# A change to a kernel

A Trainium2 kernel in raw Bass. Each change is traced through the code before it is run; then its result is given, and at the end why.

## The inputs

From the reference program:

~~~python
D_MODEL = 1024
BATCH = 1
SEQ = 256
DEPTH = 2
CHUNK = 64
Q_BLOCK = 128
EPS = 1e-6
ML_HEADS = 4
ML_HD = 256
ML_W = ML_HEADS * ML_HD
ML_CONV = 4
GLA_HEADS = 4
GLA_DK = 64
GLA_DV = 128
GLA_WK = GLA_HEADS * GLA_DK
GLA_W = GLA_HEADS * GLA_DV
GLA_RANK = 16
GLA_TAU = 16.0
DSA_HEADS = 4
DSA_HD = 128
DSA_W = DSA_HEADS * DSA_HD
IDX_HEADS = 8
IDX_DIM = 64
TOPK_MAX = 256
REL_BUCKETS = 32
REL_MAX_DIST = 128
D_MIX = ML_W + GLA_W + DSA_W
COLUMN_LAYOUT = (
    ('ml_q', ML_W), ('ml_k', ML_W), ('ml_v', ML_W), ('ml_o', ML_W), ('ml_z', ML_W),
    ('ml_i', ML_HEADS), ('ml_f', ML_HEADS),
    ('gla_q', GLA_WK), ('gla_k', GLA_WK), ('gla_v', GLA_W), ('gla_a', GLA_RANK), ('gla_r', GLA_W),
    ('dsa_q', DSA_W), ('dsa_k', DSA_W), ('dsa_v', DSA_W), ('dsa_z', DSA_W),
    ('idx_q', IDX_HEADS * IDX_DIM), ('idx_k', IDX_DIM), ('idx_w', IDX_HEADS),
)
N_IN = sum(width for _, width in COLUMN_LAYOUT)
DEPTH_2 = 1
D_FF = 2816
A_HEADS = 8
A_HEAD_DIM = 64
def setup_inputs(seed=0):
    out = dict(first_inputs(seed))
    for name, value in second_inputs(seed + 1).items():
        if name != "x":
            out[name + "_2"] = value
    return out
def setup_inputs(seed=0):
    import zlib
    import numpy as np
    out = dict(_drawn_inputs(seed))
    spreads = {}
    factors = {'ml_conv_b': 6.504,
     'ml_b_i': 64.0,
     'ml_norm_g': 4.247,
     'gla_b_a': 8.0,
     'gla_norm_g': 6.184,
     'dsa_q_g': 8.0,
     'dsa_k_g': 8.0,
     'rel_bias': 3.843,
     'ffn1_norm_2': 3.202,
     'mix_norm_2': 3.166,
     'gmlp_ln_g_2': 8.0,
     'gmlp_ln_b_2': 51.002,
     'gmlp_b_s_2': 4.285,
     'b_gate_2': 8.0,
     'ffn2_norm_2': 3.488}
    for name, (base, spread) in spreads.items():
        noise = np.random.default_rng([zlib.crc32(name.encode()), seed]).standard_normal(out[name].shape)
        drawn = base * np.exp(spread * noise) if base else spread * noise
        out[name] = jnp.asarray(drawn.astype(out[name].dtype))
    for name, factor in factors.items():
        out[name] = (out[name] * factor).astype(out[name].dtype)
    return out
~~~

## The kernel

This version passes the check below. Parts that the changes do not touch are left out, as marked.

~~~python
from contextlib import ExitStack
import numpy as np
import concourse.bass as bass
from concourse import mybir
F32 = mybir.dt.float32
F32R = mybir.dt.float32r
I32 = mybir.dt.int32
ALU = mybir.AluOpType
ACT = mybir.ActivationFunctionType
AX_X = mybir.AxisListType.X
P = 128
D = 1024
T = 256
KT = D // P
LAYERS = 2
EPS = 1e-6
# ... lines 17 to 20 left out
R_MQ, R_MV, R_DZ, R_GR, R_MO, R_MZ, R_END = 18, 34, 38, 42, 46, 54, 62
DQ_SLOT = 6
MQ_SLOT = 26
GATED = R_END - R_DZ
# ... lines 25 to 31 stand in the diff
FFN_SLOTS = 3 * FFN_TILES
MIX_IN_SLOTS, GATE_SLOTS, BRANCH_SLOTS, MIX_OUT_SLOTS = 20, 16, 8, 8
FFN1_AT = LAYERS * LAYER_SLOTS
MIX_AT = FFN1_AT + FFN_SLOTS
BRANCH_AT = MIX_AT + MIX_IN_SLOTS + GATE_SLOTS
MIX_OUT_AT = BRANCH_AT + BRANCH_SLOTS
FFN2_AT = MIX_OUT_AT + MIX_OUT_SLOTS
TOTAL_SLOTS = FFN2_AT + FFN_SLOTS
# ... lines 40 to 59 left out
def on_vector(p):
    if p < 0:
        return p in (-RING, -RING + 1)
    if p < LAYER_SLOTS:
# ... lines 64 to 66 left out
            return p == 3
        return p >= 54 and p % 3 == 0
# ... lines 69 to 75 stand in the diff
C_SEL = C_LEV + (LEVELS - 1) * P
C_CAUS = C_SEL + 4 * P
C_END = C_CAUS + 3 * P
HOT = 384
YS = 4
V_G, V_MG, V_GG, V_DQ, V_DK, V_GAINS = 0, 8, 16, 20, 21, 22
V_CW, V_CB, V_GB, V_BI, V_BF, V_WA = 22, 86, 102, 104, 105, 106
V_END = V_WA + 256
U_F1, U_MIX, U_F2, U_FIN, U_GAINS, U_B = 0, 8, 16, 24, 32, 32
U_END = U_B + 16
# ... lines 86 to 92 stand in the diff
FINAL_AT = (LAYERS + 1) * (KT // 2)
class Steps:
# ... lines 95 to 100 left out
def build(nc, d, out):
    ctx = ExitStack()
    with ctx:
        def sb(name, shape, dt=F32):
            return ctx.enter_context(nc.sbuf_tensor(name, shape, dt))
# ... lines 106 to 109 left out
        const = sb("const", [P, C_END])
# ... lines 111 to 119 left out
        var = sb("var", [P, 1024])
# ... lines 121 to 142 left out
        mq = sb("mq", [P, 8, T])
        dec = sb("dec", [P, 4, 384])
# ... lines 145 to 151 stand in the diff
        scaled = ex[:, 2:4, :]
        sqs = y[:, 8:16, :].rearrange("p a t -> p (a t)")
        biasm = y[:, 8:14, :].rearrange("p a t -> p (a t)").rearrange("p (u n) -> p u n", u=3)
# ... lines 155 to 174 left out
        ps = [ctx.enter_context(nc.psum_tensor(f"ps{b}", [P, 512], F32)) for b in range(8)]
# ... lines 176 to 183 left out
        bias_rows = nc.dram_tensor("bias_rows", [4, P, HOT], F32)
        ident = const[:, C_ID:C_ID + P]
        ones = const[:, C_ONE:C_ONE + P]
        tri = const[:, C_TRI:C_TRI + P]
        names = """g_in const_in par_in par2_in rb_in bias_ps bias_sb bias_out bias_in pads hi y_hi y_lo x_f x_hi b_hi b_lo rest_in tap
        dve_steps act_steps pool_steps slots_used evac gated
        sq ssq var0 rms0 u_hi u_lo early xs_free sq_sum rms_last last_f x_g ffn_t ffn_u x_lo gatef gateln arow gateT gateT_ev iwT iwT_ev rows dec_d dec_e dec_m emr_in
# ... lines 191 to 197 stand in the diff
        slot_in = [sem(f"slot_in{s}") for s in range(RAW)]
        lo = [sem(f"lo{s}") for s in range(RAW)]
        x_in = [sem(f"x_in{c}") for c in range(N_UPDATES)]
        def both(r):
            return r.rearrange("p (o t) -> p o t", o=1).broadcast_to((P, 2, T))
        block = ctx.enter_context(nc.Block())
        @block.sync
        def _(sp):
            def fetch(g, slot):
                p = g % LAYER_SLOTS
                if g < FFN1_AT and DQ_SLOT <= p < DQ_SLOT + 8:
                    first, q = slot - (p - DQ_SLOT) % 4, (p - DQ_SLOT) % 4
                    src = d["w"][first:first + 4, :, 2 * P * q:2 * P * (q + 1)].rearrange("j p n -> p j n")
                    sp.dma_start(raw[:, g % RAW, :].rearrange("p (j n) -> p j n", j=4), src)\
                        .then_inc(slot_in[g % RAW], 16)
                else:
                    sp.dma_start(raw[:, g % RAW, :], d["w"][slot]).then_inc(slot_in[g % RAW], 16)
            fetch(0, 0)
            fetch(1, 1)
            for c in range(1, N_UPDATES):
                sp.dma_start(x[:, 2 * c:2 * c + 2, :], d["x"][:, 2 * c:2 * c + 2, :]).then_inc(x_in[c], 16)
            for a in (0, 32):
                sp.dma_start(rb[a:a + 32, :], d["rel"]).then_inc(S["rb_in"], 16)
                sp.dma_start(hot[a:a + 32, :], d["hot"]).then_inc(S["rb_in"], 16)
            for g in range(2, RAW):
                fetch(g, g)
            sp.dma_start(const[:, C_LEV:], d["const"][:, C_LEV:]).then_inc(S["rest_in"], 16)
            sp.dma_start(par2[:], d["par2"]).then_inc(S["par2_in"], 16)
            def stored_at(g):
                if g < FFN1_AT:
                    p = g % LAYER_SLOTS
                    return g + 4 if 50 <= p < 54 else g - 4 if 54 <= p < 58 else g
                for at in (FFN1_AT, FFN2_AT):
# ... lines 231 to 246 stand in the diff
                if k < KT - 2:
                    sp.wait_ge(S["x_f"], FINAL_AT + k // 2 + 1)
                    if k == KT - 4:
                        sp.wait_ge(S["last_f"], 1)
                else:
                    sp.wait_ge(S["last_f"], 2)
                sp.dma_start(out[:, k:k + 2, :], xn[:, k:k + 2, :]).then_inc(S["stored"], 16)
            sp.wait_ge(S["stored"], 16 * (KT // 2))
        @block.gpsimd
        def _(pool):
            def split(p, reg=0, per=0):
                g = p + RING
                if not on_vector(p):
                    pool.wait_ge(S["hi"], reg * per + (g + 1))
                    for a in range(0, SLOT, SLOT // 4):
                        part = slice(a, a + SLOT // 4)
# ... lines 263 to 269 stand in the diff
            pool.tensor_copy(hot_r, hot)
# ... lines 271 to 279 left out
            for it in range(LAYERS):
# ... lines 281 to 285 left out
                def level_keys(lv):
                    pool.wait_ge(S["lev_e"], it * LEVELS + lv)
                    if lv >= 2:
                        pool.wait_ge(S["lev_ps"], it * (LEVELS + 1) + lv - 1)
                    n = 1 << lv
                    def first(ap):
# ... lines 292 to 295 left out
                jobs = {31: [(decay_mask, 0)], 33: [(decay_mask, 1)], 35: [(decay_mask, 2)],
# ... lines 297 to 299 left out
                def clear_rows():
                    pool.wait_ge(S["slots_used"], it * LAYER_SLOTS + 1)
                    pool.memset(rows_r.bitcast(F32), 0.0).then_inc(S["rows_hi"], 1)
                jobs[0] = [(clear_rows,)]
                for p in range(IN_SLOTS):
                    for job, *which in jobs.get(p, ()):
                        job(*which)
                    split(p, it, LAYER_SLOTS)
                for i in range(OUT_SLOTS):
                    split(IN_SLOTS + i, it, LAYER_SLOTS)
            def ffn(at):
                for p in range(at, at + FFN_SLOTS):
                    if p + RING < TOTAL_SLOTS:
# ... lines 313 to 326 stand in the diff
            pool.tensor_tensor(xn[:, KT - 3, :], xn[:, KT - 3, :], rms[:, 0:T], ALU.mult).then_inc(S["last_f"], 1)
# ... lines 328 to 330 left out
        def _(act):
# ... lines 332 to 337 left out
            def inverse_root(n, v, r, ready, count, done):
                act.wait_ge(ready, count)
                step(act.activation(r, v, ACT.Ln))
                act.activation(r, r, ACT.Exp, scale=-0.5).then_inc(done, 1)
# ... lines 342 to 344 left out
            def split(p, reg=0, per=0):
                g = p + RING
                if p >= 0:
                    act.wait_ge(S["slots_used"], reg * per + (p + 1))
                act.wait_ge(slot_in[g % RAW], reg * (16 * per // RAW) + 16 * (g // RAW + 1))
                act.activation(ring[:, g % RING, 0, :], raw[:, g % RAW, :], ACT.Copy).then_inc(S["hi"], 1)
# ... lines 351 to 380 left out
            act.dma_start(const[:, 0:C_LEV], d["const"][:, 0:C_LEV]).then_inc(S["const_in"], 16)
# ... lines 382 to 386 left out
            for h in range(4):
                act.wait_ge(S["bias_ps"], h + 1)
                act.activation(relu4[:, h, :], ps[4 + h][:, 0:HOT], ACT.Copy, scale=-1.0).then_inc(S["bias_sb"], 1)
            act.wait_ge(S["bias_sb"], 4)
            act.dma_start(bias_rows.ap().rearrange("h p n -> p h n"), relu4).then_inc(S["bias_out"], 16)
            for p in range(-RING + 4, 0):
                split(p)
            for it in range(LAYERS):
                act.wait_ge(S["par_in"], it * 16 + 16)
                def row_results():
# ... lines 397 to 400 left out
                    act.activation(iwr[0:8, :], rows[96:104, :], ACT.Copy).then_inc(S["evac"], 1)
# ... lines 402 to 404 left out
                def evacuate(r):
                    act.wait_ge(S["slots_used"], it * LAYER_SLOTS + slots_until(r))
                    src = ps[r % 4]
# ... lines 408 to 417 left out
                    elif r < R_MV:
# ... lines 419 to 421 left out
                        ins = act.activation(ca[:, m % 2, :], src[:, 0:T], ACT.Identity,
                                             scale=par[:, V_CW + 4 * m + 3:V_CW + 4 * m + 4],
                                             bias=par[:, V_CB + m:V_CB + m + 1])
# ... lines 425 to 439 left out
                def gate_softplus():
                    act.wait_ge(S["gatef"], it + 1)
                    step(act.activation(gate[0:4, G_E, :], gate[0:4, G_E, :], ACT.Exp, scale=-1.0))
                    act.activation(gate[0:4, G_E, :], gate[0:4, G_E, :], ACT.Ln, bias=1.0).then_inc(S["gateln"], 1)
# ... lines 444 to 453 left out
                def forget_softplus():
                    act.wait_ge(S["gl_abs"], it + 1)
                    step(act.activation(gs[:, 1, :], gs[:, 1, :], ACT.Exp, scale=-1.0))
                    act.activation(gs[:, 1, :], gs[:, 1, :], ACT.Ln, bias=1.0).then_inc(S["gl_ln"], 1)
                def decay_top(h):
                    act.wait_ge(S["rows"], it * 4 + h + 1)
                    act.activation(emr[:, h, :], ps[6 + h % 2][:, T:2 * T], ACT.Exp, scale=-1.0).then_inc(S["emr_in"], 1)
                def decay(h):
                    act.wait_ge(S["dec_d"], it * 4 + h + 1)
                    act.activation(dec[:, h, :], dec[:, h, :], ACT.Exp, scale=-1.0).then_inc(S["dec_e"], 1)
                def level_exp(lv):
                    act.wait_ge(S["lev_d"], it * LEVELS + lv)
                    if lv >= 2:
                        act.wait_ge(S["lev_k"], it * LEVELS + lv - 1)
                    n, half = 1 << lv, 1 << (lv - 1)
                    dst = gs[:, 2, :].rearrange("p (m n) -> p m n", n=n)
                    src = gs[:, 1, :].rearrange("p (m n) -> p m n", n=n)
# ... lines 471 to 473 left out
                def across():
                    act.wait_ge(S["lev_ps"], it * (LEVELS + 1) + LEVELS + 1)
                    for e in range(2):
                        act.activation(gax[:, e, :, :].rearrange("p a t -> p (a t)"), ps[6 + e][:, 0:T],
                                       ACT.Copy).then_inc(S["levx_ev"], 1)
                def dsa_square(w, tt):
# ... lines 480 to 489 left out
                def dsa_across(w, c):
# ... lines 491 to 502 left out
                def gla_square():
                    act.wait_ge(S["dl"], it * 3 + 3)
                    act.wait_ge(S["gout_ev"], it * 2 + 2)
                    act.activation(sqs[:, 0:1024], y[:, 0:4, :].rearrange("p a t -> p (a t)"), ACT.Square)\
                        .then_inc(S["gsq"], 1)
                def ml_square(g):
                    act.wait_ge(S["gated"], it * GATED + (R_MO - R_DZ + 4 * g + 4))
                    act.activation(mq[:, 4 * g:4 * g + 4, :].rearrange("p a t -> p (a t)"),
                                   y[:, 8 + 4 * g:12 + 4 * g, :].rearrange("p a t -> p (a t)"), ACT.Square)\
                        .then_inc(S["hsq"], 1)
                def dsa_root(w):
                    inverse_root(it, dvar_ps(w), qf[:, 8 * w:8 * w + 8], S["dvar"], it * 2 + 2 - w,
                                 S["drms"])
# ... lines 516 to 521 stand in the diff
                        n = P if u == 0 else T
                        c = q if u == 0 else 2 + 2 * u + q
                        ins = act.activation(lg[:, u, q * n:(q + 1) * n], lg[:, u, q * n:(q + 1) * n], ACT.Exp, scale=-1.0,
                                             bias=lmin[:, c:c + 1], accum_out=lsum[:, c:c + 1])
                    ins.then_inc(S["dl_e"], 1)
                def dsa_turned(u):
                    act.wait_ge(S["dT"], it * 3 + u + 1)
                    act.activation(pT[:, u, :], ps[4 + u % 2][:, :], ACT.Copy).then_inc(S["dT_ev"], 1)
                def dsa_out(g):
                    act.wait_ge(S["dpv"], it * 2 + g + 1)
                    act.activation(y[:, 4 + 2 * g:6 + 2 * g, :].rearrange("p a t -> p (a t)"), ps[4 + g][:, :],
                                   ACT.Copy, scale=0.5).then_inc(S["dpv_ev"], 1)
                def gla_outs():
                    act.wait_ge(S["gout"], it + 1)
                    for c in range(2):
                        act.activation(y[:, 2 * c:2 * c + 2, :].rearrange("p a t -> p (a t)"), ps[6 + c][:, :],
                                       ACT.Copy).then_inc(S["gout_ev"], 1)
                def gla_root():
                    log_and_exp()
                    inverse_root(it, var[:, :], rms[:, :], S["gvar"], it + 1, S["grms"])
                def silu_tanh(m):
                    act.wait_ge(S["conv_out"], it * 16 + m + 1)
                    act.activation(ps[(R_MQ + m) % 4][:, T:2 * T], ca[:, m % 2, :], ACT.Tanh, scale=0.5)\
                        .then_inc(S["conv_e"], 1)
                def y_tile(i):
                    act.wait_ge(S["gated"], it * GATED + (i + 5 if i < 4 else i - 3 if i < 8 else i + 9))
# ... lines 548 to 561 stand in the diff
                jobs = {8: [(index_relu, 0)], 9: [(index_relu, 1), (forget_gate,)],
                        10: [(index_relu, 2), (forget_softplus,)], 11: [(index_relu, 3)],
# ... lines 564 to 570 stand in the diff
                        29: [(dsa_turned, 0)], 30: [(dsa_turned, 1)], 31: [(dsa_turned, 2), (gla_root,)],
                        33: [(dsa_out, 0)], 35: [(dsa_out, 1)],
                        50: [(load_parameters,)], 60: [(y_tile, 0)], 61: [(y_tile, 1)], 62: [(y_tile, 2)], 63: [(y_tile, 3)],
                        65: [(ml_root, 0)], 69: [(ml_root, 1)]}
                for lv in range(1, LEVELS + 1):
                    jobs.setdefault(16 + lv, []).insert(0, (level_exp, lv))
                jobs[9].append((rows_hi,))
# ... lines 578 to 585 stand in the diff
                factor(it)
                split(1, it, LAYER_SLOTS)
                row_results()
                split(2, it, LAYER_SLOTS)
                split(3, it, LAYER_SLOTS)
                norm(it, gains, V_G, it * LAYER_SLOTS + EARLY)
                gate_softplus()
                split(4, it, LAYER_SLOTS)
                split(5, it, LAYER_SLOTS)
                for r in range(1, EARLY):
                    early_result(r)
                for p in range(EARLY, IN_SLOTS):
                    for r in results_at(p):
                        evacuate(r)
                    if 0 < p - MQ_SLOT <= 16:
                        silu_tanh(p - MQ_SLOT - 1)
# ... lines 602 to 609 stand in the diff
                    if i + YS < OUT_SLOTS:
                        y_tile(i + YS)
                early(it + 1, par, V_G)
                squares(it + 1)
                for p in range(LAYER_SLOTS - 2, LAYER_SLOTS):
                    split(p, it, LAYER_SLOTS)
            act.wait_ge(S["x_new"], (LAYERS + 1) * N_UPDATES)
            act.dma_start(dec[:, :, :].rearrange("p a n -> p (a n)")[:, 0:1024], d["wT"]).then_inc(S["wT_in"], 16)
            act.dma_start(qe[:, :, :, :].rearrange("p a b t -> p (a b t)"), d["ln"]).then_inc(S["ln_in"], 16)
            act.dma_start(gat4[:, 0, :, :], d["bs"]).then_inc(S["ln_in"], 16)
            def ffn(at, n, h_done, last):
# ... lines 621 to 624 left out
                def product_hi(f):
                    act.wait_ge(S["ffn_h"], h_done + f + 1)
                    act.activation(ys[:, f % YS, 0, :], ca[:, f % 2, :], ACT.Copy).then_inc(S["y_hi"], 1)
# ... lines 628 to 659 left out
            def m_evacuate(r):
                done = MIX_AT + (r + 1 if r < 8 else 12 if r < 10 else 16 if r < 12 else r + 5)
                act.wait_ge(S["slots_used"], done)
                src = ps[r % 4]
# ... lines 664 to 669 left out
                else:
                    c, dst = r - 16, mq if r < 24 else dqk
                    ins = act.activation(dst[:, c % 8, :], src[:, 0:T], ACT.Tanh, scale=0.5,
                                         bias=gains2[:, U_B + c:U_B + c + 1])
                ins.then_inc(S["evac"], 1)
            def softmax_exp(h):
                act.wait_ge(S["a_max"], h + 1)
                for a, b, c in ((0, P, 2 * (h % 2)), (P, 3 * P, 2 * (h % 2) + 1)):
                    ins = act.activation(lg[:, h % 2, a:b], lg[:, h % 2, a:b], ACT.Exp, scale=-1.0,
                                         bias=lmin[:, c:c + 1], accum_out=lsum[:, c:c + 1])
                ins.then_inc(S["a_e"], 1)
            def turned(h):
# ... lines 682 to 684 left out
                act.activation(pml[:, h % 2, :], ps[7][:, 0:384], ACT.Copy).then_inc(S["a_T_ev"], 1)
# ... lines 686 to 689 left out
            def gelu_tanh(c):
                act.wait_ge(S["ge_t"], c + 1)
                act.activation(gs[:, c % 2, :], gs[:, c % 2, :], ACT.Tanh, scale=GELU_B).then_inc(S["ge_e"], 1)
# ... lines 693 to 755 left out
        def _(dve):
            step = Steps(dve, S["dve_steps"])
            tt, ts, stt = dve.tensor_tensor, dve.tensor_scalar, dve.scalar_tensor_tensor
            def flat(ap):
                return ap.rearrange("p a t -> p (a t)")
# ... lines 761 to 764 left out
            def mean_square(dst, src, n, done):
                ts(dst, src, 1.0 / n, EPS, ALU.mult, ALU.add).then_inc(done, 1)
            def split(p, reg=0, per=0):
                g = p + RING
                if on_vector(p):
                    dve.wait_ge(S["hi"], reg * per + (g + 1))
                    tt(ring[:, g % RING, 1, :], raw[:, g % RAW, :], ring[:, g % RING, 0, :].bitcast(F32),
                       ALU.subtract).then_inc(lo[g % RAW], 1)
# ... lines 773 to 845 left out
            for it in range(LAYERS):
# ... lines 847 to 860 left out
                def gate_scan():
# ... lines 862 to 870 left out
                    tt(gate[0:4, G_FM, :], gate[0:4, G_CUM, :], gate[0:4, G_M, :], ALU.add).then_inc(S["arow"], 1)
# ... lines 872 to 881 left out
                def index_sum(p):
                    for e in range(2):
                        h = 2 * p + e
                        dve.wait_ge(S["idx_relu"], it * 8 + h + 1)
                        for k, (a, b) in enumerate(((0, P), (P, 3 * P))):
                            src, w = ps[4 + e][:, a:b], iw[:, k, h:h + 1]
# ... lines 888 to 896 left out
                def forget_abs():
                    dve.wait_ge(S["gl_x"], it + 1)
                    stt(gs[:, 1, :], gs[:, 0, :], -1.0, gs[:, 0, :], ALU.mult, ALU.max).then_inc(S["gl_abs"], 1)
# ... lines 900 to 910 left out
                def top(rounds):
# ... lines 912 to 916 left out
                def penalty():
# ... lines 918 to 923 left out
                def dsa_mean(w):
                    dve.wait_ge(S["dsq"], it * 4 + 4 - 2 * w)
                    evacuated(R_GK if w else R_GV)
                    mean_square(dvar_ps(w), kf[:, 8 * w:8 * w + 8], P, S["dvar"])
                def dsa_factors(w):
# ... lines 929 to 940 left out
                def level_distance(lv):
# ... lines 942 to 944 left out
                    if lv >= 3:
                        dve.wait_ge(S["lev_ps"], it * (LEVELS + 1) + (lv - 1))
# ... lines 947 to 949 left out
                def level_queries(lv):
                    if lv == LEVELS:
                        dve.wait_ge(S["lev_ps"], it * (LEVELS + 1) + LEVELS)
                    dve.wait_ge(S["lev_e"], it * LEVELS + lv)
                    n = 1 << lv
                    def second(ap):
                        return ap.rearrange("p (m n) -> p m n", n=n)[:, :, n // 2:]
                    tt(second(flat(qe[:, lv % 2, :, :])), second(flat(gq[:, :, :])), second(gs[:, 2, :]),
                       ALU.mult).then_inc(S["lev_q"], 1)
                def level_take(lv):
                    if lv == 0:
                        dve.wait_ge(S["lev_ps"], it * (LEVELS + 1) + 1)
                    n, half = (1 << lv, (1 << lv) // 2) if lv else (P, 0)
                    m = ident if lv == 0 else const[:, C_LEV + (lv - 1) * P:C_LEV + lv * P]
                    m = m.rearrange("p (o m n) -> p o m n", o=1, n=n)[:, :, :, half:]\
                        .broadcast_to((P, 4, P // n, n - half))
                    for e in range(2):
                        src = ps[6 + e][:, :].rearrange("p (a m n) -> p a m n", a=4, n=n)[:, :, :, half:]
                        dst = gat4[:, e, :, :].rearrange("p a (m n) -> p a m n", n=n)[:, :, :, half:]
                        if lv == 0:
                            ins = tt(dst, src, m, ALU.mult)
                        else:
# ... lines 972 to 981 stand in the diff
                    nh, n = (4, P) if u == 0 else (2, T)
                    pen = score[:, 0:P] if u == 0 else score[:, P:3 * P]
                    for q in range(nh):
                        at = slice(q * n, (q + 1) * n)
                        f = q if u == 0 else 4 + 2 * (u - 1) + q
                        ins = stt(lg[:, u, at], ps[4 + u % 2][:, at], qf[:, f:f + 1], biasm[:, u, at],
                                  ALU.mult, ALU.add)
# ... lines 989 to 993 left out
                    dve.tensor_reduce(lmin[:, c:c + nh], L, AX_X, ALU.min).then_inc(S["dl_max"], 1)
                def dsa_scale(u):
                    dve.wait_ge(S["dl_e"], it * 3 + u + 1)
                    nh, n = (4, P) if u == 0 else (2, T)
# ... lines 998 to 1006 left out
                def gla_norm(c):
# ... lines 1008 to 1013 left out
                def convolve(m):
# ... lines 1015 to 1018 left out
                    for j in range(3):
                        late = 3 - j
# ... lines 1021 to 1029 left out
                    ins.then_inc(S["conv_out"], 1)
                def conv_silu(m):
                    dve.wait_ge(S["conv_e"], it * 16 + m + 1)
                    dst = mq[:, m, :] if m < 8 else mk[:, m - 8, :]
                    stt(dst, ps[(R_MQ + m) % 4][:, T:2 * T], 1.0, ca[:, m % 2, :], ALU.add, ALU.mult).then_inc(S["mqk_in"], 1)
                def ml_weight(h):
                    dve.wait_ge(S["ms"], it * 4 + h + 1)
# ... lines 1037 to 1052 stand in the diff
                    for i in range(4):
                        k = 4 * g + i
                        ins = stt(y[:, 8 + k, :], y[:, 8 + k, :], gains[:, V_MG + k:V_MG + k + 1],
                                  rms[:, i // 2 * T:(i // 2 + 1) * T], ALU.mult, ALU.mult)
                    step(ins)
                def output_gate(r):
                    evacuated(r)
                    if r == R_DZ:
                        dve.wait_ge(S["dpv_ev"], it * 2 + 2)
# ... lines 1062 to 1068 stand in the diff
                        step(stt(up, e, 1.0, ps[r % 4][:, 0:T], ALU.add, ALU.mult))
                        ins = tt(y[:, i, :], y[:, i, :], up, ALU.mult)
                    ins.then_inc(S["gated"], 1)
                def y_tile(i):
                    split_y(y[:, i, :], i % YS, it * OUT_SLOTS + (i + 1))
                jobs = {8: [(index_columns,), (index_sum, 0)], 9: [(index_sum, 1)],
                        10: [(forget_abs,), (rows_lo,), (index_sum, 2)],
# ... lines 1076 to 1095 stand in the diff
                        times_factor(rows[0:104, :], 0, 1.0)
# ... lines 1097 to 1191 left out
            def softmax(h):
# ... lines 1193 to 1198 left out
            def softmax_scale(h):
# ... lines 1200 to 1205 left out
            def gelu_in(c):
                dve.wait_ge(S["evac"], LAYERS * R_END + (12 if c < 2 else 16))
                src = gv[:, c, :] if c < 2 else flat(y[:, 2 * c - 4:2 * c - 2, :])
# ... lines 1209 to 1211 left out
                tt(t, t, src, ALU.mult).then_inc(S["ge_t"], 1)
            def gelu_out(c):
                dve.wait_ge(S["ge_e"], c + 1)
                src = gv[:, c, :] if c < 2 else flat(y[:, 2 * c - 4:2 * c - 2, :])
# ... lines 1216 to 1227 left out
            def layer_factor():
# ... lines 1229 to 1232 left out
            def layer_norm(c):
# ... lines 1234 to 1238 left out
                tt(gv[:, c, :], gv[:, c, :], ln[:, 512:1024], ALU.add).then_inc(S["vln"], 1)
            def spatial(pr):
                dve.wait_ge(S["sg"], pr + 1)
                src = ps[4 + pr][:, 0:T].rearrange("p (c i) -> p c i", c=2)
                b = gat4[:, 0, pr, :].rearrange("p (o i) -> p o i", o=1).broadcast_to((P, 2, P))
                dst = ps[4 + pr][:, T:2 * T]
                step(tt(dst.rearrange("p (c i) -> p c i", c=2), src, b, ALU.add))
                stt(dst, y[:, pr, :], 0.5, dst, ALU.mult, ALU.mult).then_inc(S["sg_done"], 1)
# ... lines 1247 to 1250 left out
            jobs2 = {8: [(softmax, 0), (softmax, 1)], 11: [(softmax_scale, 0), (softmax_scale, 1)],
                     12: [(softmax, 2)], 14: [(softmax_scale, 2), (softmax, 3)],
# ... lines 1253 to 1260 stand in the diff
                jobs2.setdefault(p, []).append((branch_lo, k))
            def early_result(r):
                dve.wait_ge(S["slots_used"], MIX_AT + r + 1)
# ... lines 1264 to 1283 left out
            def merge(n):
                dve.wait_ge(S["slots_used"], BRANCH_AT + n + 1)
# ... lines 1286 to 1288 left out
                tt(mq[:, n, :], a, dqk[:, n, :], ALU.add).then_inc(S["merged"], 1)
# ... lines 1290 to 1312 left out
        def _(pe):
            mm = pe.matmul
# ... lines 1315 to 1333 left out
            def around_squares(bank, slot, n):
                tile_product(bank, 0, slot, xs_part, range(KT // 2), final=False)
                sum_squares(n)
                tile_product(bank, 0, slot, xs_part, range(KT // 2, KT), first=False).then_inc(S["slots_used"], 1)
# ... lines 1338 to 1410 left out
            for it in range(LAYERS):
# ... lines 1412 to 1464 left out
                def dsa_across(w, c):
# ... lines 1466 to 1479 left out
                def level(lv):
# ... lines 1481 to 1501 left out
                    last.then_inc(S["lev_ps"], 1)
                def gla_out():
                    pe.wait_ge(S["levx_ev"], it * 2 + 2)
                    pe.wait_ge(S["lev_ev"], it * LEVELS + LEVELS)
# ... lines 1506 to 1520 left out
                def dsa_logits(u):
                    if u == 0:
                        pe.wait_ge(S["dqk_in"], it * 4 + 4)
                    if u == 1:
                        pe.wait_ge(S["lev_d"], it * LEVELS + LEVELS)
# ... lines 1526 to 1556 left out
                def ml_scores(h):
                    if h == 0:
                        pe.wait_ge(S["gvar"], it + 1)
                    else:
                        pe.wait_ge(S["mp"], it * 4 + h)
                    pe.wait_ge(S["mqk_in"], it * 16 + 16)
# ... lines 1563 to 1565 left out
                    for c in range(2):
                        last = mm(ps[6][:, T:3 * P], mk[:, 2 * h + c, P:T], mq[:, 2 * h + c, P:T],
                                  start=(c == 0), stop=(c == 1))
                    last.then_inc(S["ms"], 1)
                def ml_values(h):
                    pe.wait_ge(S["mp"], it * 4 + h + 1)
                    if h % 2 == 0:
                        evacuated(R_MV + 1 + h)
# ... lines 1574 to 1581 stand in the diff
                        mm(o, lhs(0), pml[:, h % 2, 0:T], start=True, stop=False)
                        last = mm(o[:, P:T], lhs(1), pml[:, h % 2, T:3 * P], start=False, stop=True)
                    last.then_inc(S["mnum"], 1)
                def ml_squares(g):
                    pe.wait_ge(S["hsq"], it * 2 + g + 1)
                    if g:
                        pe.wait_ge(S["hvar"], it * 2 + 1)
# ... lines 1589 to 1592 left out
                    last.then_inc(S["hssq"], 1)
                jobs = {8: [(index_columns,), (index_logits, 0)],
# ... lines 1595 to 1607 left out
                for p in range(IN_SLOTS):
# ... lines 1609 to 1619 left out
                    else:
# ... lines 1621 to 1633 left out
                        if r == 1:
                            arrived(0)
                            first_two((0, 0), (1, 1), xs_part, early_ready(it),
                                      lambda: pe.wait_ge(S["hi"], it * LAYER_SLOTS + 2), lambda: arrived(1), it == 0)
# ... lines 1638 to 1641 left out
                pe.wait_ge(S["hvar"], it * 2 + 2)
# ... lines 1643 to 1648 left out
            def ffn(at, n, h_done, y_done):
# ... lines 1650 to 1655 left out
                for f in range(2, FFN_TILES):
                    slot = at + 4 + 3 * (f - 2)
                    if f == 2:
                        pe.wait_ge(S["ffn_t"], h_done + 1)
                    else:
# ... lines 1661 to 1667 stand in the diff
                        pe.wait_ge(S["ffn_u"], h_done + 1)
                    tile_product(2 * (f % 2) + 1, 0, slot + 1, xs_part).then_inc(S["slots_used"], 1)
# ... lines 1670 to 1698 left out
            def values2(h):
# ... lines 1700 to 1706 left out
                mm(o, dv[:, 0, v], pml[:, h % 2, 0:T], start=True, stop=False)
                mm(o[:, P:T], dv[:, 1, v], pml[:, h % 2, T:3 * P], start=False, stop=True)\
# ... lines 1709 to 1715 stand in the diff
                if pr == 2:
                    pe.wait_ge(S["a_pv_ev"], 4)
                for e in range(2):
                    g = 2 * pr + e
                    for c in range(2):
                        last = mm(ps[4 + pr][64 * e:64 * e + 64, c * P:(c + 1) * P],
                                  gv[:, c, g * 64:g * 64 + 64], wT[:, g, :], start=True, stop=True)
# ... lines 1723 to 1801 left out
    for lv in range(1, LEVELS):
# ... lines 1803 to 1851 left out
    both = in_tiles(np.concatenate([a["w_branch_attn_2"][0], a["w_branch_gmlp_2"][0]], 0))
# ... lines 1853 to 1887 left out
~~~

## The check

Each version is built for the chip and then run in the instruction-level simulator with its race detector on. The run must end, and the outputs must be finite and agree with the reference within bounds. A version can fail by a data race, a semaphore race, a deadlock, NaN or inf, wrong values, a read of memory that it has not written, or a refusal by the build. The simulator fills memory that was never written with NaN and refuses most reads of bytes that still belong to an earlier tile. The race detector takes semaphore waits and drains, with what follows from them, as order. Queue order serves between TensorE's matmuls and transposes, except in the row-tile case below; on another engine it does not order a compute instruction's write after an earlier compute instruction's read, whatever the distance. It also counts as data races, when nothing orders them, two engines on one PSUM bank and 32-partition quadrant, reads included; two matmuls from different row tiles of one tiling mode into one bank and quadrant; and two Pool instructions in which different Q7 cores both read or both write the same 16 partitions, the cores being counted from each operand's start partition. A wait on an engine's compute instruction covers its earlier compute instructions. Most reads of SBUF or PSUM bytes last written under another tensor's name are refused, padding included.

## Change 1, to the kernel above

~~~diff
--- before.py
+++ after.py
@@ -25,7 +25,6 @@
 IN_SLOTS, OUT_SLOTS = 74, 16
 EARLY, M_EARLY = 6, 8
 AWAKE = 5
-BIAS_AT = 28
 PAUSE = 4
 LAYER_SLOTS = IN_SLOTS + OUT_SLOTS
 FFN_TILES = 2816 // P
@@ -69,7 +68,7 @@
     if FFN1_AT <= p < MIX_AT or p >= FFN2_AT:
         f = p - FFN1_AT if p < MIX_AT else p - FFN2_AT
         return f % 2 == 1 and f < FFN_SLOTS - 4
-    return p % 3 == 0 and p >= MIX_AT + 5 and p != BRANCH_AT + 6
+    return p % 3 == 0 and p >= MIX_AT + 9 and p != BRANCH_AT + 6
 LEVELS = 8
 C_ID, C_ONE, C_TRI = 0, P, 2 * P
 C_LEV = 3 * P
@@ -86,7 +85,6 @@
 NEG = -1e30
 BARRED, TAKEN = -1e38, -3e38
 TOPK = 64
-DEN_MAX, TINY = 1e18, 1e-18
 GELU_A, GELU_B = 0.044715, 0.7978845608028654
 N_UPDATES = 4
 FINAL = LAYERS + 3
@@ -145,7 +143,6 @@
         emr = sb("emr", [P, 4, T])
         pml = sb("pml", [P, 2, 384])
         rden = sb("rden", [P, T])
-        tiny = sb("tiny", [P, 1])
         y = sb("y", [P, 16, T])
         xn = y[:, 0:8, :]
         rows = mq[:, 6, :]
@@ -191,7 +188,7 @@
         gl_ps gl_x gl_abs gl_ln gl_cum lev_d lev_e lev_q lev_k lev_ps lev_ev levx_ev
         gout gout_ev gsq gssq gvar grms idx_ps idx_relu idx_used pen
         dsq dvar drms k_scaled q_fac tokT dqk_in rows_hi rows_lo bias_r pick_in dl_ps dl dl_max dl_e dl_p dT dT_ev dpv dpv_ev
-        conv_out conv_e mqk_in ms mp mnum num_ev den den_sq hsq hssq hvar hrms
+        conv_out conv_e mqk_in ms mp mnum hj hsq hssq hvar hrms
         sum_out x_new ffn_e ffn_h a_ps a_max a_e a_p a_T a_T_ev a_pv a_pv_ev
         at_done wT_in wT_cut ln_in ge_t ge_e ge_done ln_v ln_r vln sg sg_done mo_e merged stored""".split()
         S = {n: sem(n) for n in names}
@@ -231,16 +228,7 @@
                     if at + 4 <= g < at + FFN_SLOTS - 2:
                         return g + (1, 1, -2)[(g - at - 4) % 3]
                 return g
-            def load_bias(it):
-                sp.wait_ge(S["bias_out"], 16)
-                sp.wait_ge(S["dvar"], it * 2 + 1)
-                for u, (h0, nh, n, first) in enumerate(((0, 4, P, T - 1), (0, 2, T, P - 1), (2, 2, T, P - 1))):
-                    src = bass.AP(bias_rows, h0 * P * HOT + first, [[HOT - 1, P], [P * HOT, nh], [1, n]])
-                    sp.dma_start(biasm[:, u, :].rearrange("p (h n) -> p h n", h=nh), src)\
-                        .then_inc(S["bias_in"], 16)
             for g in range(RAW, TOTAL_SLOTS):
-                if g in (BIAS_AT, LAYER_SLOTS + BIAS_AT):
-                    load_bias(g // LAYER_SLOTS)
                 sp.wait_ge(lo[g % RAW], g // RAW)
                 fetch(g, stored_at(g))
             for k in range(0, KT, 2):
@@ -263,7 +251,6 @@
                         last = pool.tensor_tensor(ring[:, g % RING, 1, part], raw[:, g % RAW, part],
                                                   ring[:, g % RING, 0, part].bitcast(F32), ALU.subtract)
                     last.then_inc(lo[g % RAW], 1)
-            pool.memset(tiny[:], TINY)
             pool.memset(ke[:, :, :, :].rearrange("p b a t -> p (b a t)"), 0.0).then_inc(S["pads"], 1)
             pool.memset(pick[:, :, :].rearrange("p h n -> p (h n)").bitcast(F32), 0.0).then_inc(S["pads"], 1)
             pool.wait_ge(S["rb_in"], 64)
@@ -313,14 +300,15 @@
                         split(p)
             ffn(FFN1_AT)
             pool.wait_ge(S["par2_in"], 16)
+            for p in range(MIX_AT, MIX_AT + 12):
+                split(p)
+            pool.wait_ge(S["wT_in"], 16)
             wT = dec[:, :, :].rearrange("p a n -> p (a n)")[:, 0:1024].rearrange("p (g i) -> p g i", g=8)
-            for p in range(MIX_AT, FFN2_AT):
+            for g in range(8):
+                last = pool.tensor_tensor(wT[:, g, :], wT[:, g, :], tri, ALU.mult)
+            last.then_inc(S["wT_cut"], 1)
+            for p in range(MIX_AT + 12, FFN2_AT):
                 split(p)
-                g = p - MIX_AT - 14
-                if g == 0:
-                    pool.wait_ge(S["wT_in"], 16)
-                if 0 <= g < 8:
-                    pool.tensor_tensor(wT[:, g, :], wT[:, g, :], tri, ALU.mult).then_inc(S["wT_cut"], 1)
             ffn(FFN2_AT)
             pool.wait_ge(S["x_g"], 3)
             pool.wait_ge(S["rms_last"], 1)
@@ -516,6 +504,12 @@
                 def load_parameters():
                     act.wait_ge(S["mqk_in"], it * 16 + 16)
                     act.dma_start(par[:], d["par"][it + 1]).then_inc(S["par_in"], 16)
+                def load_bias():
+                    act.wait_ge(S["bias_out"], 16)
+                    for u, (h0, nh, n, first) in enumerate(((0, 4, P, T - 1), (0, 2, T, P - 1), (2, 2, T, P - 1))):
+                        src = bass.AP(bias_rows, h0 * P * HOT + first, [[HOT - 1, P], [P * HOT, nh], [1, n]])
+                        act.dma_start(biasm[:, u, :].rearrange("p (h n) -> p h n", h=nh), src)\
+                            .then_inc(S["bias_in"], 16)
                 def dsa_exp(u):
                     act.wait_ge(S["dl_max"], it * 3 + u + 1)
                     for q in range(4 if u == 0 else 2):
@@ -548,14 +542,6 @@
                     if i >= YS:
                         act.wait_ge(S["slots_used"], it * LAYER_SLOTS + (IN_SLOTS + i - YS + 1))
                     act.activation(ys[:, i % YS, 0, :], y[:, i, :], ACT.Copy).then_inc(S["y_hi"], 1)
-                def ml_numerator(h):
-                    act.wait_ge(S["mnum"], it * 4 + h + 1)
-                    act.activation(y[:, 8 + 2 * h:10 + 2 * h, :].rearrange("p a t -> p (a t)"), ps[4][:, :],
-                                   ACT.Copy).then_inc(S["num_ev"], 1)
-                def den_square():
-                    act.wait_ge(S["den"], it * 4 + 4)
-                    e = emr[:, :, :].rearrange("p h t -> p (h t)")
-                    act.activation(e, e, ACT.Square, scale=EPS ** 0.5, bias=tiny[:, 0:1]).then_inc(S["den_sq"], 1)
                 def ml_root(g):
                     log_and_exp()
                     inverse_root(it, var[:, 0:512], rms[:, 0:512], S["hvar"], it * 2 + g + 1, S["hrms"])
@@ -564,7 +550,7 @@
                         12: [(decay_top, 0)], 13: [(decay_top, 1)], 14: [(decay_top, 2), (decay, 0), (dsa_square, 1, 0)],
                         15: [(dsa_across, 0, 0), (decay_top, 3), (decay, 1), (dsa_square, 1, 1)], 16: [(decay, 2)],
                         17: [(dsa_across, 0, 1), (decay, 3), (dsa_root, 1)], 18: [(dsa_square, 0, 0)],
-                        20: [(dsa_across, 1, 0)], 21: [(dsa_square, 0, 1)],
+                        19: [(load_bias,)], 20: [(dsa_across, 1, 0)], 21: [(dsa_square, 0, 1)],
                         22: [(dsa_across, 1, 1)], 23: [(dsa_root, 0)],
                         25: [(dsa_exp, 0)],
                         26: [(dsa_exp, 1), (across,)], 28: [(gla_outs,), (dsa_exp, 2)],
@@ -578,8 +564,6 @@
                 jobs[28].append((gla_square,))
                 jobs[62].append((ml_square, 0))
                 jobs[66] = [(ml_square, 1)]
-                late = {46: [(ml_numerator, 0)], 48: [(ml_numerator, 1)], 51: [(ml_numerator, 2)],
-                        53: [(ml_numerator, 3)], 57: [(den_square,)]}
                 if it:
                     log_and_exp()
                 split(0, it, LAYER_SLOTS)
@@ -602,8 +586,6 @@
                     for job, *which in jobs.get(p, ()):
                         job(*which)
                     split(p, it, LAYER_SLOTS)
-                    for job, *which in late.get(p, ()):
-                        job(*which)
                 for i in range(OUT_SLOTS):
                     if i < OUT_SLOTS - 2:
                         split(IN_SLOTS + i, it, LAYER_SLOTS)
@@ -972,10 +954,10 @@
                             ins = dve.copy_predicated(dst, m.bitcast(I32), src)
                     ins.then_inc(S["lev_ev"], 1)
                 def level(lv):
+                    level_take(lv)
                     level_queries(lv + 1)
                     if lv + 2 <= LEVELS:
                         level_distance(lv + 2)
-                    level_take(lv)
                 def dsa_logit(u):
                     dve.wait_ge(S["bias_in"], it * 48 + 48)
                     dve.wait_ge(S["dl_ps"], it * 3 + u + 1)
@@ -1037,16 +1019,17 @@
                     dve.wait_ge(S["dec_m"], it * 4 + h + 1)
                     stt(pml[:, h % 2, :], ps[6][:, 0:384], 1.0 / 64, dec[:, h, :], ALU.mult, ALU.mult)\
                         .then_inc(S["mp"], 1)
-                def ml_denominator(h):
+                def ml_divide(h):
                     dve.wait_ge(S["mnum"], it * 4 + h + 1)
-                    e = emr[:, h, :]
-                    step(stt(e, e, DEN_MAX, ps[5][:, 0:T], ALU.min, ALU.max))
-                    stt(e, ps[5][:, 0:T], -1.0, e, ALU.mult, ALU.max).then_inc(S["den"], 1)
+                    step(stt(rden[:], ps[5][:, 0:T], -1.0, emr[:, h, :], ALU.mult, ALU.max))
+                    step(tt(rden[:], ps[5][:, 0:T], rden[:], ALU.max))
+                    step(dve.reciprocal(rden[:], rden[:]))
+                    r = rden[:].rearrange("p (o t) -> p o t", o=1).broadcast_to((P, 2, T))
+                    tt(y[:, 8 + 2 * h:10 + 2 * h, :], ps[4][:, :].rearrange("p (a t) -> p a t", a=2), r, ALU.mult)\
+                        .then_inc(S["hj"], 1)
                 def ml_mean(g):
                     dve.wait_ge(S["hssq"], it * 2 + g + 1)
-                    dve.wait_ge(S["den_sq"], it + 1)
-                    stt(var[:, 0:512], ps[7][:, :], 1.0 / (4 * 2 * P), flat(emr[:, 2 * g:2 * g + 2, :]),
-                        ALU.mult, ALU.add).then_inc(S["hvar"], 1)
+                    mean_square(var[:, 0:512], ps[7][:, :], 4 * 2 * P, S["hvar"])
                 def ml_norm(g):
                     dve.wait_ge(S["hrms"], it * 2 + g + 1)
                     refine(var[:, 0:512], rms[:, 0:512])
@@ -1062,7 +1045,6 @@
                     e, up = ex[:, (r - R_DZ) % 4, :], ps[r % 4][:, T:2 * T]
                     if R_MO <= r < R_MZ:
                         i = 8 + r - R_MO
-                        dve.wait_ge(S["num_ev"], it * 4 + (r - R_MO) // 2 + 1)
                         ins = stt(y[:, i, :], up, 1.0, y[:, i, :], ALU.add, ALU.mult)
                     else:
                         i = 4 + r - R_DZ if r < R_GR else r - R_GR if r < R_MO else 8 + r - R_MZ
@@ -1076,20 +1058,19 @@
                         11: [(gate_columns,), (index_sum, 3), (bar,)], 12: [(forget_scan,), (layer_gains,)],
                         13: [(decay, 0), (top, 1)], 14: [(decay, 1), (top, 1)],
                         15: [(decay, 2), (top, 1)], 16: [(decay, 3), (level_distance, 1), (top, 1)],
-                        17: [(top, 1), (dsa_mean, 1), (top, 1)], 18: [(dsa_factors, 1)],
-                        22: [(dsa_mean, 0), (top, 1)], 23: [(penalty,), (dsa_factors, 0)],
+                        17: [(dsa_mean, 1), (top, 1)], 18: [(dsa_factors, 1), (top, 1)], 19: [(top, 1)],
+                        20: [(top, 1)], 22: [(dsa_mean, 0), (penalty,)], 23: [(dsa_factors, 0)],
                         24: [(dsa_logit, 0)], 25: [(dsa_logit, 1)], 26: [(dsa_scale, 0)],
                         27: [(dsa_scale, 1), (dsa_logit, 2)], 29: [(dsa_scale, 2)],
                         30: [(gla_mean,)],
-                        44: [(ml_weight, 0)], 45: [(ml_weight, 1)], 46: [(ml_denominator, 0)],
-                        47: [(ml_weight, 2)], 48: [(ml_denominator, 1), (gla_norm, 0)], 49: [(ml_weight, 3)],
-                        50: [(gla_norm, 1)], 51: [(ml_denominator, 2)],
-                        53: [(ml_denominator, 3)], 60: [(y_tile, 0)], 61: [(y_tile, 1)], 62: [(y_tile, 2)],
+                        44: [(ml_weight, 0)], 45: [(ml_weight, 1)], 46: [(ml_divide, 0)],
+                        47: [(ml_weight, 2)], 48: [(ml_divide, 1), (gla_norm, 0)], 49: [(ml_weight, 3)],
+                        50: [(gla_norm, 1)], 51: [(ml_divide, 2)],
+                        53: [(ml_divide, 3)], 60: [(y_tile, 0)], 61: [(y_tile, 1)], 62: [(y_tile, 2)],
                         63: [(y_tile, 3)], 64: [(ml_mean, 0)], 65: [(ml_norm, 0)],
                         68: [(ml_mean, 1)], 69: [(ml_norm, 1)]}
                 for lv in range(LEVELS):
                     jobs.setdefault(18 + lv, []).insert(0, (level, lv))
-                jobs[18].insert(0, (top, 1))
                 def early_result(r):
                     dve.wait_ge(S["slots_used"], it * LAYER_SLOTS + (r + 1))
                     if r == 0:
@@ -1253,8 +1234,8 @@
                      16: [(softmax_scale, 3), (softmax, 4), (gelu_in, 0), (gelu_in, 1)],
                      18: [(softmax_scale, 4), (softmax, 5), (gelu_out, 0)],
                      20: [(softmax_scale, 5), (softmax, 6), (gelu_out, 1), (layer_stats,)],
-                     22: [(softmax_scale, 6), (softmax, 7)], 23: [(layer_factor,)],
-                     24: [(softmax_scale, 7), (gelu_in, 2), (layer_norm, 0)], 25: [(gelu_in, 3), (gelu_out, 2)],
+                     22: [(softmax_scale, 6), (softmax, 7), (layer_factor,)], 23: [(layer_norm, 0)],
+                     24: [(softmax_scale, 7), (gelu_in, 2)], 25: [(gelu_in, 3), (gelu_out, 2)],
                      26: [(layer_norm, 1), (gelu_out, 3)],
                      30: [(spatial, 0), (spatial, 1)], 32: [(spatial, 2), (spatial, 3)]}
             for k, p in enumerate((17, 21, 25, 28, 35, 35, 35, 35)):
@@ -1574,8 +1555,7 @@
                     if h == 0:
                         pe.wait_ge(S["dpv_ev"], it * 2 + 2)
                     else:
-                        pe.wait_ge(S["den"], it * 4 + h)
-                        pe.wait_ge(S["num_ev"], it * 4 + h)
+                        pe.wait_ge(S["hj"], it * 4 + h)
                     for o, lhs in ((ps[4][:, 0:T], lambda s: mv[:, s, 2 * h * P:(2 * h + 1) * P]),
                                    (ps[4][:, T:2 * T], lambda s: mv[:, s, (2 * h + 1) * P:(2 * h + 2) * P]),
                                    (ps[5][:, 0:T], lambda s: ones)):
@@ -1661,7 +1641,7 @@
                         pe.wait_ge(S["y_lo"], y_done + f - 1)
                     here(slot)
                     if f == PAUSE:
-                        mm(ps[2 * (f % 2)][:, 0:T], ident, const[:, 0:T], start=True, stop=True)
+                        mm(ps[2 * (f % 2)][:, 0:P], ident, ones, start=True, stop=True)
                     tile_product(2 * (f % 2), 0, slot, xs_part).then_inc(S["slots_used"], 1)
                     here(slot + 1)
                     if f == 2:
@@ -1709,7 +1689,7 @@
                     .then_inc(S["a_pv"], 1)
             def spatial(pr):
                 pe.wait_ge(S["vln"], 2)
-                pe.wait_ge(S["wT_cut"], 8)
+                pe.wait_ge(S["wT_cut"], 1)
                 wT = dec[:, :, :].rearrange("p a n -> p (a n)")[:, 0:1024].rearrange("p (g i) -> p g i", g=8)
                 if pr == 0:
                     pe.wait_ge(S["a_max"], 8)
~~~

### Trace

1. Hunks in diff order.
   - `BIAS_AT` is removed.
   - `on_vector` uses `MIX_AT + 9` in place of `+ 5`.
   - `DEN_MAX`, `TINY` and the tensor `tiny` go. Semaphores `num_ev`, `den`, `den_sq` go and `hj` comes.
   - `load_bias` moves from the SP queue to the ACT queue (job 19) without its `dvar` wait. It writes `biasm` = y[8:14].
   - Pool: `tiny` memset gone; the `wT` cut is a block of 8 with one increment.
   - ACT: `ml_numerator`, `den_square` and the `late` table go.
   - DVE: `level` calls `level_take` first; `ml_divide` replaces `ml_denominator`; `ml_mean` uses `mean_square`; `output_gate` loses its `num_ev` wait; `top` rounds, layer factor and layer norm move.
   - PE: `ml_values` waits `hj`; the FFN pause matmul narrows to 128 columns; `spatial` waits `wT_cut` 1.

2. `on_vector`: LAYER_SLOTS = 74 + 16 = 90, FFN_SLOTS = 66, so MIX_AT = 246, divisible by 3. Only p = 252 changes owner, from DVE to Pool. Both split functions test the same predicate and both increment `lo[g % RAW]` once, so the counts hold.

3. `load_bias`: is the write of y[8:14] still after the w=1 squares? The removed wait was `dvar` >= it*2+1. On ACT, job 17 runs `dsa_root(1)`, whose `inverse_root` waits `dvar` >= it*2+2-1 = it*2+1, two slots before job 19. That is the same value. The w=0 squares were not covered by the old wait either, so the new issue point loses nothing there. `bias_in` gains 48 per layer and `dsa_logit` waits it*48+48, the full sum; the Trainium skill (DMA page) states that only the full count means all data landed. The reload in layer 1 follows `dvar` >= 3, a DVE increment later than that engine's layer 0 reads. Closed.

4. `ml_divide` operands: `stt(rden, ps[5], -1.0, emr)`, `tt(rden, ps[5], rden)`, `tt(y, ps[4], r)`. Each has one PSUM tensor input, which the Trainium skill's PSUM page allows for VectorE. Reciprocal is SBUF to SBUF. Shapes: y slice [P,2,256], ps[4] as [P,2,256], r broadcast [P,2,256].

5. `rden` reuse: does `ml_divide(1)` overwrite `rden` while `ml_divide(0)` still reads it? It waits `mnum` 2; PE `ml_values(1)` waited `hj` 1, which is posted by that last read. Closed for h = 1, 2, 3. The same wait frees ps[4] and ps[5] before PE rewrites them. `ml_weight(2)` at 47 rewrites pml[0] after `ml_divide(0)` waited `mnum` 1.

6. `output_gate` for R_MO reads y[8..15] with no wait on `hj`. Counting back from R_MQ = 18 at slot 26, R_MO falls near slot 58, after `ml_divide(3)` at 53. The R_GR gates between them pass through `step(stt(up, ...))`; a step's wait covers the earlier DVE writes. Closed.

7. Values: before, the variance was mean(num²) + eps·den²; now the numerator is divided first and `mean_square(..., 4 * 2 * P, ...)` adds eps. These agree up to scale, and the gate's factor 2 still matches the 4. In the arithmetic alone, an infinite `emr` gives reciprocal 0, hence zero.

8. `wT_cut`: eight Pool multiplies, the last one increments; the wait for 1 covers the earlier ones. The Pool waits `wT_in` 16, which ACT issues before its FFN, so no cycle. `top` rounds: 13, 14, 15, 16, 17, 18, 19, 20 are eight, as before, and `penalty` follows at 22. The pause matmul writes [P,128] from `ones`, which is initialised. `layer_factor` at 22 follows `softmax(7)`, so ACT's `softmax_exp(7)` is fed; its ACT partner's slot is left out.

9. `level`: `level_take(lv)` reads `ps[6 + e]`, written by PE `level(lv)`, which posts `lev_ps` to it*9 + lv + 1. Which line makes DVE wait for that? Inside `level_take`, only `if lv == 0: dve.wait_ge(S["lev_ps"], it * (LEVELS + 1) + 1)`. For lv >= 1 there is none.

10. In the old order the wait came from its neighbours. Level 1: `level_distance(3)` waits `lev_ps` >= 3-1 = 2, then `level_take(1)` needs 2. Level 4: `level_distance(6)` waits 5, take needs 5. Level 6: `level_distance(8)` waits 7, take needs 7. Level 7: no distance, but `level_queries(8)` waits `lev_ps` >= LEVELS = 8, take needs 8. Each value matches exactly.

11. New order, first layer. Level 0: take waits 1, then `level_queries(1)`, `level_distance(2)` (no wait, since 2 < 3). Level 1 at slot 19, inserted at the front of its job list: `level_take(1)` runs with `lev_ps` known only to be >= 1; it needs 2. Its wait for 2 now stands behind it in `level_distance(3)`. Middle, level 4: known from `level_distance(5)` is 4, needed 5. Last, level 7: known 7, needed 8; the wait for 8 comes after the read.

12. Could another wait close it? PE `level(1)` itself needs `lev_q` 1, which `level_queries(1)` posts only in DVE's level 0, now after take(0). So the matmuls of level 1 start late and DVE reaches `level_take(1)` soon after. The visible jobs between, `dsa_factors(1)` and `top`, hang on ACT roots and DVE itself, not on the level matmuls. PE's job table is left out; it could order some levels by accident, but no printed line does.

13. Consequence: PE writes ps[6] and ps[7] while DVE's `copy_predicated` reads the same banks and quadrants. Nothing printed orders the pair. The Trainium skill's PSUM page calls this a bank collision, and the engines run independently. The read could also take the preceding level's scores, giving wrong values, but the missing order is met first.

14. Weighing: bias, division, wT and gating close on named lines. The moved `level_take` loses the only printed wait for its level's scores, for lv = 1 to 7 in both layers. The forecast is a data race on ps[6]/ps[7] between TensorE's level matmuls and VectorE's take, with an unseen wait as the one way out.

Verdict before the run: it fails with a data race (chance of passing: 21 in 100).

### Result

The version failed with a data race.

~~~text
PsumBankConflict: PSUM bank conflict (core 0): DVE READ(ps6) and the earlier PE WRITE(ps6) both use PSUM bank 6, partitions 0-31, and nothing orders them: the earlier instruction is PE instruction #420 and engine DVE is only synchronized with PE instructions through #401.
Prior Instruction I-7635 :  PE Matmult out=[dt.float32@ps6_set+385:[[512, 128], [2, 64]]] in=[dt.float32@qke_set+897:[[2048, 64], [2, 64]], dt.float32@qke_set+1920:[[2048, 64], [1, 128]]] start_tensor_calc=True stop_tensor_calc=True tile_size=(64, 128) tile_position=(0, 0) 
Current Instruction I-4910 : DVE CopyPredicated wait:S[dve_steps]>=32 out=[dt.float32@gat_set+1:[[1536, 128], [2, 256]]] in=[dt.int32@const_set+385:[[2176, 128], [0, 4], [2, 64]], dt.float32@ps6_set+1:[[512, 128], [2, 256]]] 
~~~

## Trying a fix

Steps 9 to 11 found this. DVE I-4910 is `level_take(1)`: const offset 385 is `C_LEV` + `half`. PE #420 writes ps6, while DVE knows PE only through #401. The repair must give each take its own `lev_ps` wait, it * 9 + lv + 1, keeping take first.

~~~diff
--- before.py
+++ after.py
@@ -940,6 +940,5 @@
                        ALU.mult).then_inc(S["lev_q"], 1)
                 def level_take(lv):
-                    if lv == 0:
-                        dve.wait_ge(S["lev_ps"], it * (LEVELS + 1) + 1)
+                    dve.wait_ge(S["lev_ps"], it * (LEVELS + 1) + lv + 1)
                     n, half = (1 << lv, (1 << lv) // 2) if lv else (P, 0)
                     m = ident if lv == 0 else const[:, C_LEV + (lv - 1) * P:C_LEV + lv * P]
~~~

Levels 0 to 7 now wait for 1 to 8 in layer 0 and 10 to 17 in layer 1, each posted by the level being taken. PE's level(lv) uses queries that DVE's level(lv - 1) already posted, so no cycle is expected. The old order held the same counts within the same slots. The remaining risk is a second fault in the moved `load_bias`, the division or the layer norm, whose partners are partly left out. Chance of passing: 85 in 100.

The patched version passed the check.

The pass confirms that the added order suffices in both layers, and the moved `load_bias`, division and layer norm passed only together with it; the patched version was not run on a chip. The patch cures the fault and gives up no part of the change. The remark on PE's queries leans on left-out lines. The wait could equally stand in `level` before `level_take(lv)`; those in `level_distance` and `level_queries(LEVELS)` now repeat it.

## Why change 1 failed

The rule comes from the message: two engines on one PSUM bank and quadrant must be ordered. Before the change, `level_distance(lv + 2)` covered the takes of levels 1 to 6 and `level_queries(8)` that of level 7. A chip could be harmed: the PSUM page says that colliding accesses raise `PSUM_COLLISION` and mostly give wrong data, and nothing printed stops the read from taking the previous level's contents (not run).

The trace in hindsight. Steps 9 to 11 decided it, and they hold.

Step 12's claim about what PE's `level(1)` waits on rests on left-out lines, and the result answers its open question: no unseen wait ordered level 1. Step 6 leans on the left-out `Steps` class and on the left-out lines that place R_MO in its slot, and steps 3 and 8 touch on left-out square and layer-factor lines. The patched version passed with these parts unchanged, which settles their doubts for the simulator only.

To carry over. When calls on one engine are reordered, list for each the semaphore value it needs and the line that waits for it; a call without a wait of its own may have relied on one in a neighbour that used to run first.
